# Third small expert position, direct fp32 use of some gate and up weight pieces, and an earlier fifth split for expert 0

A Trainium2 kernel in raw Bass, reviewed for correctness before it was run.

## The reference

~~~python
import jax, jax.numpy as jnp
from jax import lax
import numpy as np
D_MODEL = 1024
BATCH = 1
SEQ = 256
DEPTH = 2
N_DENSE = (DEPTH + 1) // 2
N_MOE = DEPTH // 2
MLA_HEADS = 8
MLA_NOPE = 64
MLA_ROPE = 32
MLA_QK = MLA_NOPE + MLA_ROPE
MLA_V = 64
MLA_Q_RANK = D_MODEL // 4
MLA_KV_RANK = D_MODEL // 4
ROPE_BASE = 10000.0
Q_BLOCK = 128
GLA_HEADS = 4
GLA_DK = 64
GLA_DV = 128
GLA_GATE_RANK = 16
GLA_TAU = 16.0
GLA_CHUNK = 16
POOL_WINDOWS = (2, 4, 8, 16)
POOL_GROUP = 128
POOL_WIDTH = 4 * POOL_GROUP
N_BRANCH = 3
BRANCH_WIDTH = 512
D_FF = 2816
N_EXPERTS = 8
TOP_K = 2
D_EXPERT = 1408
EPS = 1e-6
IN_SPLITS = (MLA_Q_RANK, MLA_KV_RANK, MLA_ROPE,
             GLA_HEADS * GLA_DK, GLA_HEADS * GLA_DK, GLA_HEADS * GLA_DV, GLA_GATE_RANK, GLA_HEADS * GLA_DV,
             POOL_WIDTH, N_BRANCH * D_MODEL)
D_IN = sum(IN_SPLITS)
kernel_name = 'hybrid_mla_gla_pool_gated_moe'
def rms_norm(x, g):
    xf = x.astype(jnp.float32)
    y = xf * lax.rsqrt(jnp.mean(xf * xf, axis=-1, keepdims=True) + EPS)
    return (y * g.astype(jnp.float32)).astype(x.dtype)
def rope(x, positions):
    half = x.shape[-1] // 2
    inv_freq = ROPE_BASE ** (-jnp.arange(half, dtype=jnp.float32) / half)
    ang = positions.astype(jnp.float32)[..., None] * inv_freq
    cos = jnp.cos(ang)[:, :, None, :]
    sin = jnp.sin(ang)[:, :, None, :]
    xf = x.astype(jnp.float32)
    x1, x2 = xf[..., :half], xf[..., half:]
    return jnp.concatenate([x1 * cos - x2 * sin, x2 * cos + x1 * sin], axis=-1).astype(x.dtype)
def causal_block_attention(q, k, v):
    B, S, H, Dq = q.shape
    nb = S // Q_BLOCK
    scale = Dq ** -0.5
    key_pos = jnp.arange(S)
    q_blocks = q.reshape(B, nb, Q_BLOCK, H, Dq).transpose(1, 0, 2, 3, 4)
    def one_block(args):
        i, qb = args
        s = jnp.einsum('bqhd,bkhd->bhqk', qb, k, preferred_element_type=jnp.float32) * scale
        q_pos = i * Q_BLOCK + jnp.arange(Q_BLOCK)
        s = jnp.where(key_pos[None, :] <= q_pos[:, None], s, -jnp.inf)
        p = jax.nn.softmax(s, axis=-1).astype(v.dtype)
        return jnp.einsum('bhqk,bkhv->bqhv', p, v)
    o = lax.map(one_block, (jnp.arange(nb), q_blocks))
    return o.transpose(1, 0, 2, 3, 4).reshape(B, S, H, v.shape[-1])
def mla_branch(c_q, c_kv, k_rope, positions, g_cq, w_uq, g_ckv, w_ukv, g_qk_q, g_qk_k):
    B, S, _ = c_q.shape
    q = (rms_norm(c_q, g_cq) @ w_uq).reshape(B, S, MLA_HEADS, MLA_QK)
    kv = (rms_norm(c_kv, g_ckv) @ w_ukv).reshape(B, S, MLA_HEADS, MLA_NOPE + MLA_V)
    k_nope, v = kv[..., :MLA_NOPE], kv[..., MLA_NOPE:]
    k_r = jnp.broadcast_to(k_rope[:, :, None, :], (B, S, MLA_HEADS, MLA_ROPE))
    k = jnp.concatenate([k_nope, k_r], axis=-1)
    q = rms_norm(q, g_qk_q)
    k = rms_norm(k, g_qk_k)
    q = jnp.concatenate([q[..., :MLA_NOPE], rope(q[..., MLA_NOPE:], positions)], axis=-1)
    k = jnp.concatenate([k[..., :MLA_NOPE], rope(k[..., MLA_NOPE:], positions)], axis=-1)
    o = causal_block_attention(q, k, v)
    return o.reshape(B, S, MLA_HEADS * MLA_V)
def gla_branch(q, k, v, gate_lr, out_gate, w_gate_up, b_gate, g_out):
    B, S, _ = q.shape
    N, C, H = S // GLA_CHUNK, GLA_CHUNK, GLA_HEADS
    f32 = jnp.float32
    log_a = jax.nn.log_sigmoid((gate_lr @ w_gate_up + b_gate).astype(f32)) / GLA_TAU
    qc = q.astype(f32).reshape(B, N, C, H, GLA_DK) * (GLA_DK ** -0.5)
    kc = k.astype(f32).reshape(B, N, C, H, GLA_DK)
    vc = v.astype(f32).reshape(B, N, C, H, GLA_DV)
    bc = jnp.cumsum(log_a.reshape(B, N, C, H, GLA_DK), axis=2)
    causal = jnp.tril(jnp.ones((C, C), dtype=bool))[None, None, :, :, None, None]
    diff = bc[:, :, :, None] - bc[:, :, None, :]
    decay = jnp.exp(jnp.where(causal, diff, -jnp.inf))
    attn = jnp.einsum('bnijhd,bnjhd->bnhij', qc[:, :, :, None] * decay, kc)
    o_intra = jnp.einsum('bnhij,bnjhv->bnihv', attn, vc)
    b_last = bc[:, :, -1]
    q_dec = qc * jnp.exp(bc)
    k_dec = kc * jnp.exp(b_last[:, :, None] - bc)
    a_last = jnp.exp(b_last)
    def step(state, xs):
        qd, kd, vv, al = xs
        o = jnp.einsum('bihd,bhdv->bihv', qd, state)
        state = al[..., None] * state + jnp.einsum('bjhd,bjhv->bhdv', kd, vv)
        return state, o
    xs = (jnp.moveaxis(q_dec, 1, 0), jnp.moveaxis(k_dec, 1, 0), jnp.moveaxis(vc, 1, 0), jnp.moveaxis(a_last, 1, 0))
    state0 = jnp.zeros((B, H, GLA_DK, GLA_DV), f32)
    _, o_inter = lax.scan(step, state0, xs)
    o = o_intra + jnp.moveaxis(o_inter, 0, 1)
    o = rms_norm(o.reshape(B, S, H, GLA_DV), g_out).astype(q.dtype)
    o = o * jax.nn.silu(out_gate.reshape(B, S, H, GLA_DV))
    return o.reshape(B, S, H * GLA_DV)
def pool_branch(u, w_pool, pool_scale):
    B, S, _ = u.shape
    uf = u.astype(jnp.float32).reshape(B, S, len(POOL_WINDOWS), POOL_GROUP)
    cs = jnp.cumsum(uf, axis=1)
    t1 = jnp.arange(1, S + 1, dtype=jnp.float32)
    outs = []
    for gi, w in enumerate(POOL_WINDOWS):
        c = cs[:, :, gi]
        c_shift = jnp.pad(c, ((0, 0), (w, 0), (0, 0)))[:, :S]
        mean = (c - c_shift) / jnp.minimum(t1, w)[None, :, None]
        outs.append(mean - uf[:, :, gi])
    pooled = jnp.stack(outs, axis=2).astype(u.dtype)
    y = jnp.einsum('bsgc,gcd->bsgd', pooled, w_pool).reshape(B, S, POOL_WIDTH)
    return y * pool_scale
def swiglu(h, w_gate, w_up, w_down):
    return (jax.nn.silu(h @ w_gate) * (h @ w_up)) @ w_down
def moe_ffn(h, w_router, w_e_gate, w_e_up, w_e_down):
    logits = jnp.einsum('bsd,de->bse', h, w_router, preferred_element_type=jnp.float32)
    top_vals, top_idx = lax.top_k(logits, TOP_K)
    top_w = jax.nn.softmax(top_vals, axis=-1)
    combine = jnp.sum(jax.nn.one_hot(top_idx, N_EXPERTS, dtype=jnp.float32) * top_w[..., None], axis=-2)
    combine = combine.astype(h.dtype)
    y = jnp.zeros_like(h)
    for e in range(N_EXPERTS):
        y = y + combine[..., e:e + 1] * swiglu(h, w_e_gate[e], w_e_up[e], w_e_down[e])
    return y
def setup_inputs(seed: int = 0) -> dict:
    key = jax.random.key(seed)
    ks = jax.random.split(key, 32)
    f32 = jnp.float32
    def w(k, shape, fan_in):
        return jax.random.normal(k, shape, f32) * fan_in ** -0.5
    def gain(k, shape):
        return 1.0 + 0.05 * jax.random.normal(k, shape, f32)
    x = jax.random.normal(ks[0], (BATCH, SEQ, D_MODEL), f32)
    offset = jax.random.randint(ks[1], (BATCH, 1), 0, 1024, dtype=jnp.int32)
    positions = jnp.arange(SEQ, dtype=jnp.int32)[None, :] + offset
    return {
        'x': x,
        'positions': positions,
        'g_mix': gain(ks[2], (DEPTH, D_MODEL)),
        'w_in': w(ks[3], (DEPTH, D_MODEL, D_IN), D_MODEL),
        'g_cq': gain(ks[4], (DEPTH, MLA_Q_RANK)),
        'w_uq': w(ks[5], (DEPTH, MLA_Q_RANK, MLA_HEADS * MLA_QK), MLA_Q_RANK),
        'g_ckv': gain(ks[6], (DEPTH, MLA_KV_RANK)),
        'w_ukv': w(ks[7], (DEPTH, MLA_KV_RANK, MLA_HEADS * (MLA_NOPE + MLA_V)), MLA_KV_RANK),
        'g_qk_q': gain(ks[8], (DEPTH, MLA_QK)),
        'g_qk_k': gain(ks[9], (DEPTH, MLA_QK)),
        'w_gla_gate_up': w(ks[10], (DEPTH, GLA_GATE_RANK, GLA_HEADS * GLA_DK), GLA_GATE_RANK),
        'b_gla_gate': 0.1 * jax.random.normal(ks[11], (DEPTH, GLA_HEADS * GLA_DK), f32),
        'g_gla_out': gain(ks[12], (DEPTH, GLA_DV)),
        'w_pool': w(ks[13], (DEPTH, len(POOL_WINDOWS), POOL_GROUP, POOL_GROUP), POOL_GROUP),
        'pool_scale': gain(ks[14], (DEPTH, POOL_WIDTH)),
        'w_branch': w(ks[15], (DEPTH, N_BRANCH, BRANCH_WIDTH, D_MODEL), BRANCH_WIDTH),
        'w_out': w(ks[16], (DEPTH, D_MODEL, D_MODEL), D_MODEL),
        'g_ffn': gain(ks[17], (DEPTH, D_MODEL)),
        'w_ffn_gate': w(ks[18], (N_DENSE, D_MODEL, D_FF), D_MODEL),
        'w_ffn_up': w(ks[19], (N_DENSE, D_MODEL, D_FF), D_MODEL),
        'w_ffn_down': w(ks[20], (N_DENSE, D_FF, D_MODEL), D_FF),
        'w_router': w(ks[21], (N_MOE, D_MODEL, N_EXPERTS), D_MODEL),
        'w_exp_gate': w(ks[22], (N_MOE, N_EXPERTS, D_MODEL, D_EXPERT), D_MODEL),
        'w_exp_up': w(ks[23], (N_MOE, N_EXPERTS, D_MODEL, D_EXPERT), D_MODEL),
        'w_exp_down': w(ks[24], (N_MOE, N_EXPERTS, D_EXPERT, D_MODEL), D_EXPERT),
    }
def reference(x, positions, g_mix, w_in, g_cq, w_uq, g_ckv, w_ukv, g_qk_q, g_qk_k, w_gla_gate_up, b_gla_gate,
              g_gla_out, w_pool, pool_scale, w_branch, w_out, g_ffn, w_ffn_gate, w_ffn_up, w_ffn_down,
              w_router, w_exp_gate, w_exp_up, w_exp_down):
    B, S, _ = x.shape
    split_points = np.cumsum(IN_SPLITS)[:-1].tolist()
    for layer in range(DEPTH):
        h = rms_norm(x, g_mix[layer])
        proj = h @ w_in[layer]
        (c_q, c_kv, k_rope, gla_q, gla_k, gla_v, gla_lr, gla_og, u_pool, gate_logits) = jnp.split(proj, split_points, axis=-1)
        y_a = mla_branch(c_q, c_kv, k_rope, positions, g_cq[layer], w_uq[layer], g_ckv[layer], w_ukv[layer],
                         g_qk_q[layer], g_qk_k[layer])
        y_b = gla_branch(gla_q, gla_k, gla_v, gla_lr, gla_og, w_gla_gate_up[layer], b_gla_gate[layer], g_gla_out[layer])
        y_c = pool_branch(u_pool, w_pool[layer], pool_scale[layer])
        ys = jnp.stack([y_a, y_b, y_c], axis=2)
        y_d = jnp.einsum('bsnc,ncd->bsnd', ys, w_branch[layer])
        gates = jax.nn.sigmoid(gate_logits.astype(jnp.float32).reshape(B, S, N_BRANCH, D_MODEL)).astype(x.dtype)
        merged = jnp.sum(gates * y_d, axis=2)
        x = x + merged @ w_out[layer]
        h = rms_norm(x, g_ffn[layer])
        i = layer // 2
        if layer % 2 == 0:
            x = x + swiglu(h, w_ffn_gate[i], w_ffn_up[i], w_ffn_down[i])
        else:
            x = x + moe_ffn(h, w_router[i], w_exp_gate[i], w_exp_up[i], w_exp_down[i])
    return x
_drawn_inputs = setup_inputs
def setup_inputs(seed=0):
    import zlib
    import numpy as np
    out = dict(_drawn_inputs(seed))
    spreads = {}
    factors = {'g_cq': 3.548, 'g_ckv': 2.795, 'g_qk_q': 4.46, 'g_qk_k': 4.525}
    for name, (base, spread) in spreads.items():
        noise = np.random.default_rng([zlib.crc32(name.encode()), seed]).standard_normal(out[name].shape)
        drawn = base * np.exp(spread * noise) if base else spread * noise
        out[name] = __import__('jax').numpy.asarray(drawn.astype(out[name].dtype))
    for name, factor in factors.items():
        out[name] = (out[name] * factor).astype(out[name].dtype)
    return out
~~~

## The kernel before

This version passed the check below.

Parts that the change does not touch are left out, as marked.

~~~python
import concourse.bass as bass
from concourse import mybir
from contextlib import ExitStack
import numpy as np
D, T, DEPTH, P = 1024, 256, 2, 128
KD = D // P
TT = T // P
H, NOPE, ROPE, DV = 8, 64, 32, 64
QK = NOPE + ROPE
HALF = ROPE // 2
RANK = D // 4
KR = RANK // P
GH, GDK, GDV, GRANK, GC = 4, 64, 128, 16, 16
TAU = 16.0
LEVELS = 8
WINDOWS = (2, 4, 8, 16)
NG = len(WINDOWS)
NBR, BW = 3, 512
KB = BW // P
DFF, NE, DE = 2816, 8, 1408
EPS = 1e-6
ROPE_BASE = 10000.0
BIG = 1024.0
NEG = -1e30
C_Q, C_KV, C_KR = 0, RANK, 2 * RANK
C_GQ = C_KR + ROPE
C_GK = C_GQ + GH * GDK
C_GV = C_GK + GH * GDK
C_LR = C_GV + GH * GDV
C_OG = C_LR + GRANK
C_U = C_OG + GH * GDV
C_G = C_U + NG * P
UF = DE
FT = UF // P
GROUPS = [(0, 3), (3, 3), (6, 3), (9, 2)]
UNIT_LOADS = ["G0", "U0", "G1", "U1", "D0", "G2", "U2", "D1", "G3", "U3", "D2", "D3"]
NDENSE = DFF // UF
CAP, FEW = 96, 64
SMALL = (3, 6)
PASSES = -(-T // FEW)
HALVES = 2 * len(UNIT_LOADS)
NSPLIT, ESPLIT = 3, 4
HALF_OF = {f"{c}{g}": 2 * UNIT_LOADS.index(f"{c}{g}") for c in "GUD" for g in range(len(GROUPS))}
DENSE_AFTER = {HALF_OF[f"U{g}"] + 1: [("gu", g)] for g in range(4)}
DENSE_AFTER.update({HALF_OF[f"G{g}"] + 1: [("gates", g)] for g in range(4)})
EGROUPS = [(0, 4), (4, 4), (8, 3)]
EDOWN = [(0, 3), (3, 3), (6, 2), (8, 3)]
EORDER = ["G0", "U0", "G1", "U1", "G2", "D0", "U2", "D1", "D2", "D3"]
EPIECES = []
# ... lines 50 to 56 left out
assert len(EPIECES) == HALVES
U_LAST = {g: max(j for j, x in enumerate(EPIECES) if x[0] == f"U{g}") for g in range(len(EGROUPS))}
EXPERT_AFTER = {U_LAST[0]: [("gu", 0)], 8: [("tr", 0)], U_LAST[1]: [("gu", 1)], 14: [("tr", 1)], 15: [("tr", 2)],
                U_LAST[2]: [("gu", 2)], 19: [("tr", 3)]}
FEW_AFTER = {2: [("fold", 0)], 4: [("folded", 0)], U_LAST[0]: [("hide", 0)], 8: [("tr", 0), ("fold", 1)], 10: [("folded", 1)],
             U_LAST[1]: [("hide", 1)], 13: [("fold", 2)], 14: [("tr", 1)], 15: [("tr", 2), ("folded", 2)], U_LAST[2]: [("hide", 2)],
             20: [("tr", 3)]}
FEW_LAG = 3
SCALES_AT, SORTED_AT = 7, 13
INFO_AFTER = 5
FIRST_ROWS_AT = 1
RW = 4
BATCHES = [(0, 2), (2, 3), (5, 3)]
FIXED = BATCHES[0][1]
BATCH_IN = {1: 1, 4: 2}
TSLOT = (0, 1, 2, 3, 4, 0, 1, 2)
BATCH_AFTER = {j: k for k, j in enumerate((6, 7, 9, 10, 12, 13, 16, 18))}
TSLOTS = 5
FIRST_ROWS = 10
LOGIT_BANKS = (6, 7)
EARLY, EARLY_PAIRS = 4, 3
LEAD_ZEROS = (3, 3, 2)
DB = 4
ROWS_DONE = NE + 1 + len(SMALL)
def expert_after(e, j):
    what = list((FEW_AFTER if e in SMALL else EXPERT_AFTER).get(j, ()))
    if e == 1 and j == INFO_AFTER:
        what.append(("info", 0))
    if e in BATCH_IN and j in BATCH_AFTER:
        what.append(("gather", BATCH_AFTER[j]))
# ... lines 87 to 100 left out
RANK_AT = [0] + [0] * (NE - 1)
# ... lines 102 to 125 left out
AUX, AUX_USES = place_aux()
# ... lines 127 to 129 left out
SLOT, NSLOT = 3072, 4
EB = P * max(n for _, n in EGROUPS)
MB = 256
PIECES = 4
PARAMS = [("g_mix", DEPTH * KD), ("g_ffn", DEPTH * KD), ("g_cq", DEPTH * KR), ("g_ckv", DEPTH * KR),
          ("b_gla_gate", DEPTH * 2), ("g_gla_out", DEPTH), ("pool_scale", DEPTH * NG),
          ("g_qk_q", DEPTH), ("g_qk_k", DEPTH)]
PCOL, NPAR = {}, 0
# ... lines 138 to 140 left out
LOADS = (["va", "vb", "cq", "ckv", "gq", "gk", "uq", "ukv", "oga", "ogb", "ua", "ub"]
         + [f"g{i}" for i in range(5)] + ["pool"] + [f"g{i}" for i in range(5, 12)]
         + ["br00", "br01", "br20", "br21", "br10", "br11"] + ["out0", "out2", "out1", "out3"])
NL = len(LOADS)
LAST_USE = {"pool": "pl1"}
W_IN = {"va": (C_GV, 256), "vb": (C_GV + 256, 272), "cq": (C_Q, 256), "ckv": (C_KV, 288), "gq": (C_GQ, 256), "gk": (C_GK, 256),
        "oga": (C_OG, 512), "ogb": (C_OG, 512), "ua": (C_U, 256), "ub": (C_U + 256, 256)}
GATE_LOADS = [f"g{i}" for i in range(12)]
BRANCH_LOADS = [f"br{n}{hf}" for n in (0, 2, 1) for hf in range(2)]
OUT_LOADS = [f"out{m}" for m in (0, 2, 1, 3)]
LATENT = {"uq": H * QK // 2, "ukv": H * (NOPE + DV) // 2}
HIGH_UNITS = 2 * PIECES + 2
SPLIT = list(W_IN) + GATE_LOADS + BRANCH_LOADS + OUT_LOADS
SPLIT_NO = {name: i for i, name in enumerate(SPLIT)}
READER = {**{x: x for x in W_IN}, "ckv": "ckv1", "ogb": "og1", "vb": "vb1", **{x: f"b{x[2]}{x[3]}1" for x in BRANCH_LOADS},
          "out2": "w01", "out3": "w11"}
HALF_K = {"oga": 0, "ogb": 1}
PIECE_WORDS = {x: KD // (2 if x in HALF_K else 1) // PIECES * W_IN[x][1] if x in W_IN else 512 for x in SPLIT}
OPEN = ["oga"] + [f"g{i}" for i in range(0, 12, 2)] + ["out0", "out1"]
USED = [PIECES if x in OPEN else PIECES - 1 for x in SPLIT]
ROUTING_KNOWN = {"logit_gap": 1, "top_inverse": 2, "order_known": 3, "passes_known": 4}
TABLES_BUILT = {"angles": 1, "windows": 2, "router_ready": 3}
SCALAR_SET = {"first_gain": 1, "gains_ready": 2, "rope_tables": 3, "top_exp": 4}
FIRST_ZEROS, MORE_ZEROS = 7, 4
assert len(UNIT_LOADS) % NSLOT == 0
def filled(segment, s):
    mixer, per = len(range(s, NL, NSLOT)), len(UNIT_LOADS) // NSLOT
    return [0, 0, mixer, NDENSE * per][segment]
def half_place(kind, j):
    if kind:
        d = EPIECES[j][0][0] == "D"
# ... lines 172 to 178 left out
NB = 6
QUADS = [f"{a}{hf}" for a in range(TT) for hf in range(2)]
HALF_MAJOR = [f"{a}{hf}" for hf in range(2) for a in range(TT)]
MIX_USES = (["hm00", "hm01", "va", "hm10", "hm11", "vb0", "vb1", "cq", "ckv0", "ckv1", "gq", "lt0", "lt1", "lr", "gk"]
# ... lines 183 to 191 left out
USES = [(L, u) for L in range(DEPTH) for u in MIX_USES]
# ... lines 193 to 202 left out
USE, MIX_END = place_uses()
def hybrid_trunk(nc, A, out):
    F32, F32R, I32, U32, BF16 = (mybir.dt.float32, mybir.dt.float32r, mybir.dt.int32, mybir.dt.uint32,
                                 mybir.dt.bfloat16)
    ALU, ACT, AX = mybir.AluOpType, mybir.ActivationFunctionType, mybir.AxisListType
    ADD, SUB, MUL, MAX, MIN = ALU.add, ALU.subtract, ALU.mult, ALU.max, ALU.min
    ctx = ExitStack()
    with ctx:
        def sb(name, shape, dt=F32):
            return ctx.enter_context(nc.sbuf_tensor(name, shape, dt))
        def over(*wanted):
            with ExitStack() as tmp:
                return [tmp.enter_context(nc.sbuf_tensor(name, shape, dt)) for name, shape, dt in wanted]
        sems = {}
        def sem(name):
            if name not in sems:
                sems[name] = ctx.enter_context(nc.semaphore(name))
# ... lines 220 to 256 left out
        PT = sb("PT", [P, 2, 3 * P])
# ... lines 258 to 261 left out
        PADW = max(WINDOWS)
# ... lines 263 to 366 left out
        PS = ctx.enter_context(nc.psum_tensor("PS", [P, 8, 512], F32))
# ... lines 368 to 377 left out
        def dense_unit(n):
            return 0, n
        def expert_unit(n):
            return 1, n
        def norm_block(w, a, c):
            return 4 * w + (a + 2 * c if w % 2 else 2 * a + c)
        def sum_no(g, t, up):
            g0, gn = GROUPS[g]
            return 2 * g0 + (gn if up else 0) + t - g0
        SUMS = {sum_no(g, t, up): (up, t) for g, (g0, gn) in enumerate(GROUPS) for t in range(g0, g0 + gn) for up in (0, 1)}
        def sum_bank(n):
            return (n + 3) % DB
        def sum_taken(eng, u, n):
            up, t = SUMS[n]
            eng.wait_ge(sem("up_added" if up else "gate_added"), FT * u + t + 1)
        def half_buffer(unit, j):
            kind, n = unit
            if kind == 0:
# ... lines 396 to 398 left out
        def split_parts(unit, j):
# ... lines 400 to 403 left out
            return w_hi_last[:, 0, 0:words], w_lo_last[:, 0, 0:words]
        def wait_hi(eng, u, j):
            b, n = half_buffer(u, j)
            eng.wait_ge(sem(f"hi_ready{b}"), n)
        def wait_lo(eng, u, j):
            b, n = half_buffer(u, j)
            eng.wait_ge(sem(f"lo_ready{b}"), n)
        def wait_used(eng, u, j):
            b, n = half_buffer(u, j)
            eng.wait_ge(sem(f"split_used{b}"), n)
        def half_words(kind, j):
            if kind:
                name, g, k0, nk = EPIECES[j]
# ... lines 417 to 420 left out
            gn = GROUPS[int(UNIT_LOADS[j // 2][1])][1]
            n = gn * D // 2
            return n, (j % 2) * n
        def by_columns(j):
            gn = EDOWN[-1][1]
            i = j // 2
            return ring[:, i % NSLOT, 0:gn * D].rearrange("p (k h c) -> p k h c", k=gn, h=2)[:, :, j % 2, :]
        def in_columns(x):
            return x.rearrange("p (k c) -> p k c", k=EDOWN[-1][1])
        def round_hi(act, u, j, kind, n, columns=False):
            b, uses = half_buffer(u, j)
            i = j // 2
            half, per, place = half_place(kind, j)
            dense_per = half_place(0, next(x for x in range(HALVES) if x // 2 % NSLOT == i % NSLOT and half_place(0, x)[0] == half))[1]
            act.wait_ge(sem(f"half_full{i % NSLOT}{half}"), 16 * (per * n + dense_per * NDENSE * kind + place + 1))
            if not isinstance(uses, int) or uses > 1:
                act.wait_ge(sem(f"split_used{b}"), uses - 1)
            if columns:
                act.activation(in_columns(split_parts(u, j)[0]), by_columns(j), ACT.Copy).then_inc(sem(f"hi_ready{b}"), 1)
                return
            words, w0 = half_words(u[0], j)
            act.activation(split_parts(u, j)[0], ring[:, i % NSLOT, w0:w0 + words], ACT.Copy)\
               .then_inc(sem(f"hi_ready{b}"), 1)
        def rest_lo(dve, u, j, columns=False):
            b, _ = half_buffer(u, j)
            wait_hi(dve, u, j)
            if columns:
                hi, lo = (in_columns(x) for x in split_parts(u, j))
                dve.tensor_tensor(lo, by_columns(j), hi.bitcast(F32), SUB).then_inc(sem(f"lo_ready{b}"), 1)
                return
            words, w0 = half_words(u[0], j)
            hi, lo = split_parts(u, j)
            dve.tensor_tensor(lo, ring[:, (j // 2) % NSLOT, w0:w0 + words], hi.bitcast(F32), SUB).then_inc(sem(f"lo_ready{b}"), 1)
        def rest_half(dve, u, j, part):
            b, _ = half_buffer(u, j)
# ... lines 456 to 460 left out
            if part:
                ins.then_inc(sem(f"lo_ready{b}"), 1)
        def wait_aux_full(eng, b, n):
            eng.wait_ge(sem(f"aux_full{b}"), n + 1)
        def wait_aux_free(eng, b, n):
            if not isinstance(n, int) or n > 0:
                eng.wait_ge(sem(f"aux_free{b}"), n)
        PER = len(UNIT_LOADS) // NSLOT
        def gate_no(L, i):
            return 2 * NBR * L + i // 2
        def piece_done(eng, L, name, p):
            x = len(SPLIT) * L + SPLIT_NO[name] - 1
            if x < 0:
# ... lines 474 to 476 left out
            if p < PIECES - 1 or last in OPEN:
                eng.wait_ge(sem("piece_used"), sum(USED) * before + sum(USED[:y]) + p + 1)
            elif last in GATE_LOADS:
                eng.wait_ge(sem("gate_full1"), gate_no(before, int(last[1:])) + 1)
            else:
                _, full, _, n = use(before, READER[last])
                eng.wait_ge(full, n + 1)
        def piece_no(L, name, p):
            return PIECES * (len(SPLIT) * L + SPLIT_NO[name]) + p
# ... lines 486 to 505 left out
        def _(sp):
# ... lines 507 to 522 left out
            def mixer_load(L, name):
# ... lines 524 to 564 left out
                else:
                    kh, c = divmod(int(name[3]), 2)
                    put(A["w_out"][L, kh * 512:(kh + 1) * 512, c * 512:(c + 1) * 512], 512)
            def unit_loads(kind, wg, wu, wd, x, uo):
                wg, wu, wd = wg[x], wu[x], wd[x]
                for i, name in enumerate(UNIT_LOADS):
# ... lines 571 to 579 left out
                    for half in range(2):
                        dst = ring[:, s, half * words:(half + 1) * words]
                        if name[0] == "D":
                            if half:
                                src = wd[g0 * P:(g0 + gn) * P, :].rearrange("(k p) c -> p k c", p=P)
                                dst = ring[:, s, 0:gn * D].rearrange("p (k c) -> p k c", k=gn)
                                sp.dma_start(dst, src).then_inc(sem(f"half_full{s}0"), 16)
                        else:
                            w = wg if name[0] == "G" else wu
                            rows = slice(half * D // 2, (half + 1) * D // 2)
                            src = w[rows, g0 * P:(g0 + gn) * P].rearrange("(k p) c -> p k c", p=P)
                            sp.dma_start(dst.rearrange("p (k c) -> p k c", k=KD // 2), src).then_inc(sem(f"half_full{s}{half}"), 16)
            def expert_loads(wg, wu, wd, x, uo, again=False):
                wg, wu, wd = wg[x], wu[x], wd[x]
                for j, (name, g, k0, nk) in enumerate(EPIECES):
                    down = name[0] == "D"
                    if down and j % 2:
                        continue
                    s, half = j // 2 % NSLOT, j % 2
                    of = j + 1 if down else j
                    if of >= 2 * NSLOT:
                        wait_lo(sp, (1, uo), of - 2 * NSLOT)
                    elif isinstance(uo, int) and uo == 0:
                        mixer_read(1, LOADS[max(x for x in range(NL) if x % NSLOT == s)])
                    else:
                        before = HALVES - 2 * NSLOT + of
                        wait_lo(sp, (1, uo - 1), before | 1 if again and EPIECES[before][0] == EORDER[-1] else before)
                    words, w0 = half_words(1, j)
                    if down:
                        g0, gn = EDOWN[g]
                        src = wd[g0 * P:(g0 + gn) * P, :].rearrange("(k p) c -> p k c", p=P)
                        dst = ring[:, s, 0:gn * (SLOT // gn)].rearrange("p (k c) -> p k c", k=gn)[:, :, 0:D]
                    else:
# ... lines 613 to 615 left out
                        dst = ring[:, s, w0:w0 + words].rearrange("p (k c) -> p k c", k=nk)
                    sp.dma_start(dst, src).then_inc(sem(f"half_full{s}{half}"), 16)
            for i, name in enumerate(LOADS):
                mixer_load(0, name)
                if i == 0:
                    sp.dma_start(x_tok[:, 1, :], x_rows[:, 1, :]).then_inc(sem("x_in1"), 16)
                if i == 1:
                    sp.wait_ge(sem("cleared"), 2)
                    for pname, n in PARAMS[1:]:
                        r0 = PCOL[pname]
                        wide = QK if pname in ("g_qk_q", "g_qk_k") else P
                        src = A[pname] if wide == QK else A[pname].rearrange("l (k p) -> (l k) p", p=P)
                        sp.dma_start(ring[r0:r0 + n, NSLOT - 1, 0:wide], src).then_inc(sem("params_in"), 16)
                    sp.wait_ge(sem("rows_cleared"), 1)
                    sp.dma_start(wgu[0:GRANK, :, :], A["w_gla_gate_up"].rearrange("l r c -> r l c")).then_inc(sem("gu_in"), 16)
# ... lines 631 to 639 left out
            fg = A["w_ffn_gate"][0].rearrange("k (u c) -> u k c", c=UF)
            fu = A["w_ffn_up"][0].rearrange("k (u c) -> u k c", c=UF)
            fd = A["w_ffn_down"][0].rearrange("(u k) c -> u k c", k=UF)
            unit_loads(0, fg, fu, fd, 0, 0)
            with sp.Fori(1, NDENSE) as i:
                unit_loads(0, fg, fu, fd, i, i)
            for name in LOADS:
                mixer_load(1, name)
            eg, eu, ed = A["w_exp_gate"][0], A["w_exp_up"][0], A["w_exp_down"][0]
            expert_loads(eg, eu, ed, 0, 0)
            for e in range(1, FIXED):
                expert_loads(eg, eu, ed, e, e)
            def expert_in(e):
                return sp.value_load(order[0:1, e:e + 1], min_val=0, max_val=NE - 1)
            sp.wait_ge(sem("routing_known"), ROUTING_KNOWN["order_known"])
            for e in range(FIXED, NE):
                expert_loads(eg, eu, ed, expert_in(e), e)
            sp.wait_ge(sem("routing_known"), ROUTING_KNOWN["passes_known"])
            npass = sp.value_load(npi[0:1, 0:1], min_val=1, max_val=PASSES)
            with sp.If(npass > 1):
                with sp.Fori(1, npass) as r:
                    for e in range(NE):
                        expert_loads(eg, eu, ed, expert_in(e) if e >= FIXED else e, r * NE + e, again=True)
        @block.tensor
        def _(pe):
            def begin(L, name):
                bank, full, free, n = use(L, name)
                if n >= 1:
                    pe.wait_ge(free, n)
                return bank, full
            def weights(L, name):
                s, r = slot_of(L, name)
# ... lines 672 to 763 left out
            IDLE_BANK = USE[(-1, "par")][0]
# ... lines 765 to 767 left out
            pe.wait_ge(sem("first_gain_in"), 16)
            pe.transpose(PS[:, 6, 0:KD], ring[0:KD, NSLOT - 1, 0:P], ident[0:KD, 0:KD]).then_inc(sem("first_gain_full"), 1)
            def parameters():
                pe.wait_ge(sem("params_in"), 16 * (len(PARAMS) - 1))
                bank, full = begin(-1, "par")
                pe.transpose(bank[:, 0:NPAR], ring[0:NPAR, NSLOT - 1, 0:P], ident[0:NPAR, 0:NPAR]).then_inc(full, 1)
            def mixer(L):
                if L == 0:
# ... lines 776 to 1012 left out
            def used(mm, u, j):
                mm.then_inc(sem(f"split_used{half_buffer(u, j)[0]}"), 1)
            def parts(u, j):
                wait_hi(pe, u, j)
# ... lines 1017 to 1021 left out
                return hi, lo
            def dense(u, first=False):
                def three(dst, whi, wlo, xhi, xlo, start, stop):
                    pe.matmul(dst, whi, xhi, start=start, stop=False, skip_group_check=True)
# ... lines 1026 to 1036 left out
                for j in range(HALVES):
# ... lines 1038 to 1058 left out
                    else:
                        up = name[0] == "U"
                        for t in range(g0, g0 + gn):
# ... lines 1062 to 1077 left out
                            if j % 2 == 1 and t < g0 + gn - 1:
                                mm.then_inc(sem("ups_full" if up else "gates_full"), 1)
                            if first and j == 0 and t == g0:
                                turn_h(0, "hf", 1, 1)
# ... lines 1082 to 1112 left out
            LAST_BANK = LOGIT_BANKS[1]
            pe.wait_ge(sem("constants"), 1 + HALF + 3 + 1)
            pe.wait_ge(sem("msel_ready"), 1)
            pe.matmul(rank_of[1], ones[:, :], msel[:, 0, :], start=True, stop=False, skip_group_check=True)
            pe.matmul(rank_of[0], tri, msel[:, 0, :], start=False, stop=True, skip_group_check=True).then_inc(sem("rank_full"), 1)
            zeros(LEAD_ZEROS[0], idle_bank)
            turn_h(1, "hf", 1, 1)
# ... lines 1120 to 1143 left out
            pe.wait_ge(sem("msel_ready"), 2)
            pe.matmul(rank_of[1], tri, msel[:, 1, :], start=False, stop=True, skip_group_check=True).then_inc(sem("rank_full"), 1)
            zeros(LEAD_ZEROS[2], LAST_BANK)
            def gather(r, batch, k):
# ... lines 1148 to 1169 left out
            def turn(r, e, n, g):
                b, uses = aux_use(r, "tr", e, g)
                g0, gn = EDOWN[g]
                of = [next(x for x, (t0, tn) in enumerate(EGROUPS) if t0 <= t < t0 + tn) for t in range(g0, g0 + gn)]
                pe.wait_ge(sem("hide_ready"), len(EGROUPS) * n + of[-1] + 1)
                wait_aux_free(pe, b, uses)
                for i in range(gn):
# ... lines 1177 to 1200 left out
            def expert(r, e, n):
# ... lines 1202 to 1221 left out
                for batch, (e0, _) in enumerate(BATCHES):
                    if e == e0 and batch:
                        gathered(batch, KD - 1)
                hTe_hi, hTe_lo = hTe[:, TSLOT[e], 0, :, :], hTe[:, TSLOT[e], 1, :, :]
                hTe_few = few_tokens(e)
                for j in range(HALVES):
                    name, g, k0, nk = EPIECES[j]
                    g0, gn = (EDOWN if name[0] == "D" else EGROUPS)[g]
                    last = e == NE - 1 and name == EORDER[-1]
                    if not last:
                        hi, lo = parts(expert_unit(n), j)
                    if e == 0 and name == "G0":
                        first_gathered(r, -(-(k0 + nk) // 2))
                    if name[0] == "D":
                        if j % 2 == 0:
                            b, uses = aux_use(r, "tr", e, g)
                            wait_aux_free(pe, b, uses + 1)
                        if name == "D0" and j % 2 == 0 and not (isinstance(n, int) and n == 0):
                            pe.wait_ge(sem("first_ready"), n)
# ... lines 1241 to 1250 left out
                            if e in SMALL:
                                mm = two(PS[:, 6 + c, :], hdT_few[:, t, :, :], hi[:, w], lo[:, w], t == 0, t == FT - 1)
                                continue
                            mm = three(PS[0:CAP, 6 + c, :], hdT_hi[:, t, :], hdT_lo[:, t, :], hi[:, w], lo[:, w],
                                       t == 0, t == FT - 1)
                    else:
                        up = name[0] == "U"
                        if k0 == 0 and not up and (g == 2 or not (isinstance(n, int) and n == 0)):
                            pe.wait_ge(sem("hide_ready"), len(EGROUPS) * n + {0: 0, 1: -1, 2: 1}[g])
                        for k in range(nk):
                            kt = k0 + k
                            if e in SMALL:
                                mm = two(PS[:, 2 * (g % 2) + up, 0:gn * P], hTe_few[:, kt, :, :], hi[:, k, :], lo[:, k, :],
                                         kt == 0, kt == KD - 1)
                                continue
                            mm = three(PS[0:CAP, 2 * (g % 2) + up, 0:gn * P], hTe_hi[:, kt, :], hTe_lo[:, kt, :],
                                       hi[:, k, :], lo[:, k, :], kt == 0, kt == KD - 1)
                    used(mm, expert_unit(n), j)
                    if e == 0 and j == 3:
                        row_scales(r)
                        if isinstance(r, int):
# ... lines 1272 to 1299 left out
        def _(pool):
            step = Chain(pool, sem("pool_step"))
            pool.memset(zb[:], 0.0).then_inc(sem("cleared"), 1)
            pool.memset(ring[:, NSLOT - 1, 0:P], 0.0).then_inc(sem("cleared"), 1)
            for t, v in ((ident, 0.0), (ones, 1.0), (eps, EPS)):
                pool.memset(t[:], v).then_inc(sem("pool_step"), 1)
# ... lines 1306 to 1357 left out
            for L in range(DEPTH):
# ... lines 1359 to 1381 left out
                W = PADW + T
# ... lines 1383 to 1466 left out
        def _(act):
# ... lines 1468 to 1493 left out
            FIRST, LAST = range(PIECES - 1), [PIECES - 1]
# ... lines 1495 to 1500 left out
            def load_gain(w):
                act.dma_start(gain, A[("g_mix", "g_ffn")[w % 2]][w // 2:w // 2 + 1, :].broadcast_to([P, D])).then_inc(sem("gain_in"), 16)
            def squared(w, a):
                if w == 0:
                    act.wait_ge(sem(f"x_in{a}"), 16)
# ... lines 1506 to 1533 left out
            def mixer(L):
# ... lines 1535 to 1749 left out
                else:
                    squared(w + 1, 0)
            def dense(u, first=False):
                def gate_up(g):
                    g0, gn = GROUPS[g]
# ... lines 1755 to 1792 left out
            def rows_out(r, e, n):
# ... lines 1794 to 1799 left out
                rows = rows_of(e)
                wait_used(act, expert_unit(n), HALVES - 1 if e < NE - 1 else HALVES - 2)
                act.activation(ye[0:rows, e % 2, 0:512], PS[0:rows, 6, :], ACT.Copy, scale=rw[0:rows, e:e + 1]).then_inc(sem("first_ready"), 1)
                if e in SMALL:
                    act.activation(ye[:, e % 2, 512:1024], PS[:, 7, :], ACT.Copy, scale=rw[:, e:e + 1]).then_inc(sem("second_ready"), 1)
            def fold(r, e, n, g):
                x = fold_no(r, e, g)
                wait_used(act, expert_unit(n), max(j for j, y in enumerate(EPIECES) if y[0] == f"G{g}"))
                if isinstance(x, int) and x == 0:
                    act.wait_ge(sem("residual_out"), 16 * TT)
# ... lines 1810 to 1813 left out
                words = EGROUPS[g][1] * P
                act.activation(folds[:, g % 2, 0:words], PS[:, 2 * (g % 2), 0:words], ACT.Copy).then_inc(sem("fold_full"), 1)
            def gate_high(r, e, n, g):
                g0, gn = EGROUPS[g]
# ... lines 1818 to 1823 left out
                else:
                    wait_used(act, expert_unit(n), U_LAST[g])
                if g or not (isinstance(n, int) and n == 0):
                    act.wait_ge(sem("hide_ready"), len(EGROUPS) * n + g)
# ... lines 1828 to 1830 left out
            def expert(r, e, n):
                for j in range(HALVES + 1):
# ... lines 1833 to 1842 left out
                            wait_aux_full(act, b, uses)
                            turned_rows = PS[:, 4 + b, 0:gn * slots_of(e)].rearrange("p (k c) -> p k c", k=gn)
                            if e in SMALL:
                                act.activation(hdT_few[:, g0:g0 + gn, 0, :], turned_rows, ACT.Copy)\
                                   .then_inc(sem("hdT_hi_ready"), 1)
                                continue
                            act.activation(hdT_hi[:, g0:g0 + gn, :], turned_rows, ACT.Copy).then_inc(sem("hdT_hi_ready"), 1)
                        elif what == "gather":
                            tokens(r, BATCH_IN[e], g)
                    if j < HALVES and not (j < EARLY and isinstance(n, int) and n == 0):
                        round_hi(act, expert_unit(n), j, 1, n, e == NE - 1 and EPIECES[j][0] == EORDER[-1])
            def one_pass(r):
                n = r * NE
                for pair in range(KD // 2):
                    first_tokens(r, pair)
                if isinstance(r, int):
                    for j in range(NSPLIT, EARLY):
                        round_hi(act, expert_unit(0), j, 1, 0)
                    squared(2 * DEPTH - 1, 1), roots(2 * DEPTH - 1)
                    act.activation(rsm[:, 10:11], eps[:, 0:1], ACT.Exp)
                    act.wait_ge(sem("rn_set"), 2 * DEPTH)
                    act.activation(rsp[:, :, 0], inv_rms(2 * DEPTH - 1), ACT.Copy).then_inc(sem("rsp_ready"), 1)
                    act.wait_ge(sem("routing_known"), ROUTING_KNOWN["logit_gap"])
                    act.activation(rsm[:, 2:4], rsm[:, 0:2], ACT.Exp).then_inc(sem("scalar_set"), 1)
                    act.activation(warmth, eps[:, 0:1], ACT.Silu)
                for e in range(NE):
                    expert(r, e, n + e)
                rows_out(r, NE - 1, n + NE - 1)
# ... lines 1871 to 1877 left out
        def _(dve):
# ... lines 1879 to 1890 left out
            def angles(js):
                TWO_PI = 2 * np.pi
# ... lines 1893 to 1942 left out
            def latent_inverse(L):
# ... lines 1944 to 1952 left out
                ins.then_inc(free, 1)
            def turn_rope(x, tmp, by_cos, by_sin, last):
                for s in range(2):
                    ins = dve.tensor_tensor(tmp[..., s * HALF:(s + 1) * HALF], x[..., (1 - s) * HALF:(2 - s) * HALF],
# ... lines 1957 to 2000 left out
            FIRST, LAST = range(PIECES - 1), [PIECES - 1]
# ... lines 2002 to 2006 left out
            def mixer(L):
# ... lines 2008 to 2020 left out
                if L:
                    gained(w, 0, 0), gained(w, 0, 1)
                    low(w, 0, 0), low(w, 0, 1)
                    wait_used(dve, dense_unit(NDENSE - 1), HALVES - 1)
                    x_dense(1, 0), gained(w, 1, 0), x_dense(1, 1), gained(w, 1, 1)
                else:
# ... lines 2027 to 2342 left out
                else:
                    chosen(1), placed(1), selected(1, *BATCHES[0], pos)
                    token_low(1, 1)
            def dense(u, first=False):
                def sum_full(g, t, up):
                    if t < GROUPS[g][1] - 1:
                        dve.wait_ge(sem("ups_full" if up else "gates_full"),
                                    (FT - len(GROUPS)) * u + sum(x[1] - 1 for x in GROUPS[:g]) + t + 1)
                    else:
                        wait_used(dve, dense_unit(u), HALF_OF[f"{'GU'[up]}{g}"] + 1)
                    return PS[:, sum_bank(sum_no(g, GROUPS[g][0] + t, up)), :].rearrange("p (s t) -> p t s", s=2)
                def gates(g):
# ... lines 2355 to 2423 left out
            def rows_out(r, e, n):
# ... lines 2425 to 2430 left out
                rows = rows_of(e)
                wait_used(dve, expert_unit(n), HALVES - 1)
                dve.tensor_scalar(ye[0:rows, e % 2, 512:1024], PS[0:rows, 7, :], rw[0:rows, e:e + 1], None, MUL)\
                   .then_inc(sem("second_ready"), 1)
# ... lines 2435 to 2450 left out
            def expert(r, e, n):
                for j in range(HALVES + 1):
# ... lines 2453 to 2468 left out
                    for what, g in expert_after(e, j - lag(e)):
                        if what in ("gu", "hide"):
                            g0, gn = EGROUPS[g]
                            dve.wait_ge(sem("sile_ready"), len(EGROUPS) * n + g + 1)
                            if what == "hide":
                                wait_used(dve, expert_unit(n), U_LAST[g])
                            rows = rows_of(e)
                            dve.tensor_tensor(hide[0:rows, g % 2, 0:gn * P], sile[0:rows, 0:gn * P],
# ... lines 2477 to 2483 left out
                                dve.tensor_tensor(hdT_few[:, g0:g0 + gn, 1, :], turned_rows,
                                                  hdT_few[:, g0:g0 + gn, 0, :].bitcast(F32), SUB).then_inc(sem(f"aux_free{b}"), 1)
                                continue
                            dve.tensor_tensor(hdT_lo[:, g0:g0 + gn, :], turned_rows,
                                              hdT_hi[:, g0:g0 + gn, :].bitcast(F32), SUB).then_inc(sem(f"aux_free{b}"), 1)
                        elif what == "info":
                            row_info(r)
                        elif what == "gather":
                            tokens(r, BATCH_IN[e], g)
                    if j < HALVES and not (j < EARLY and isinstance(n, int) and n == 0):
                        rest_lo(dve, expert_unit(n), j, e == NE - 1 and EPIECES[j][0] == EORDER[-1])
            def sorted_places():
                dve.wait_ge(sem("totals_full"), 1)
                dve.wait_ge(sem("constants"), 1 + HALF + 3 + 1)
                step(dve.tensor_copy(counts, PS[:, LOGIT_BANKS[1], NE:2 * NE]))
                step(dve.tensor_tensor(key, counts, key_off, ADD))
                step(dve.tensor_tensor(smaller, key.unsqueeze(1).broadcast_to([P, NE, NE]), key.unsqueeze(2).broadcast_to([P, NE, NE]),
                                       ALU.is_lt))
                step(dve.tensor_reduce(size_rank, smaller, AX.X, ADD))
# ... lines 2503 to 2507 left out
                dve.tensor_tensor(twin, ident[:, 0:FEW], ident[:, FEW:P], ADD)
                dve.tensor_copy(order[:, FIXED:NE], expert_at[:, FIXED:NE]).then_inc(sem("routing_known"), 1)
            def sorted_selected(r, a):
                where = pos_placed if isinstance(r, int) else pos_left
# ... lines 2512 to 2515 left out
                    dve.wait_ge(sem("pos_step"), r + 1)
            def scales(r):
                dve.wait_ge(sem("rsl_full"), r + 1)
                dve.tensor_reduce(rsl[0:CAP, 0:FIXED], PS[0:CAP, 6, 0:2 * FIXED].rearrange("p (e s) -> p e s", s=2), AX.X, ADD)\
                   .then_inc(sem("rsl_ready"), 1)
            def most_rows():
                step(dve.tensor_tensor(rsm[:, 0:2], rt8[:, :, 1], rt8[:, :, 0], SUB))
                inverse(2 * DEPTH - 1)
                dve.tensor_tensor(rsm[:, 0:2], rsm[:, 0:2], inv_rms(2 * DEPTH - 1), MUL).then_inc(sem("routing_known"), 1)
                dve.wait_ge(sem("rsp_ready"), 1)
                dve.tensor_tensor(rsp[:, :, 1], inv_rms(2 * DEPTH - 1), rsp[:, :, 0].bitcast(F32), SUB).then_inc(sem("rsp_ready"), 1)
            def top_inverse():
                dve.wait_ge(sem("scalar_set"), SCALAR_SET["top_exp"])
                step(dve.tensor_scalar(rsm[:, 4:6], rsm[:, 2:4], 1.0, None, ADD))
                dve.reciprocal(rsm[:, 4:6], rsm[:, 4:6]).then_inc(sem("routing_known"), 1)
            def passes():
                step(dve.tensor_tensor(key, counts_placed, weight_at, MUL))
                step(dve.tensor_reduce(rsm[:, 8:9], key, AX.X, MAX))
                step(dve.tensor_scalar(rsm[:, 9:10], rsm[:, 8:9], float(CAP), 1.0, ALU.is_gt, ADD))
# ... lines 2535 to 2550 left out
            def one_pass(r):
                n = r * NE
                e0, ne = BATCHES[0]
                if not isinstance(r, int):
                    for a in range(TT):
                        selected(a, e0, ne, pos_left)
                for pair in range(KD // 2):
                    first_tokens(r, pair)
                if isinstance(r, int):
                    for j in range(2, EARLY):
                        rest_lo(dve, (1, 0), j)
                    most_rows()
                for e in range(NE):
                    expert(r, e, n + e)
                    if e == 1 and isinstance(r, int):
                        passes()
                rows_out(r, NE - 1, n + NE - 1)
            one_pass(0)
            dve.wait_ge(sem("routing_known"), ROUTING_KNOWN["passes_known"])
# ... lines 2570 to 2573 left out
class Chain:
    def __init__(self, eng, sem):
        self.eng, self.sem, self.n = eng, sem, 0
    def __call__(self, ins):
# ... lines 2578 to 2580 left out
    def wait(self):
        self.eng.wait_ge(self.sem, self.n)
_INS = ["x", "positions", "g_mix", "w_in", "g_cq", "w_uq", "g_ckv", "w_ukv", "g_qk_q", "g_qk_k", "w_gla_gate_up",
        "b_gla_gate", "g_gla_out", "w_pool", "pool_scale", "w_branch", "w_out", "g_ffn", "w_ffn_gate", "w_ffn_up",
        "w_ffn_down", "w_router", "w_exp_gate", "w_exp_up", "w_exp_down"]
def kernel(**inputs):
# ... lines 2587 to 2592 left out
    for name in _INS:
        a = _np.ascontiguousarray(inputs[name])
        arrays[f"in_{name}_dram"] = a
        aps[name] = nc.dram_tensor(f"in_{name}_dram", a.shape, _mybir.dt.from_np(a.dtype), kind="ExternalInput").ap()
    out = nc.dram_tensor("out_dram", (1, T, D), _mybir.dt.float32, kind="ExternalOutput").ap()
# ... lines 2598 to 2601 left out
~~~

## The change

The change gives positions 2, 4 and 6 the 64-row treatment instead of 3 and 6, and moves the third token gather from expert 4 to expert 3. In the first pass, the middle piece of G0, U0, G1 and U1 of each small expert is multiplied straight from the load ring as plain fp32. That saves the Scalar and Vector engines the hi/lo split, and the tensor engine keeps the piece semaphores in step. Expert 0's fifth piece is also split earlier, inside the routing arithmetic.

~~~diff
--- before.py
+++ after.py
@@ -35,9 +35,9 @@
 GROUPS = [(0, 3), (3, 3), (6, 3), (9, 2)]
 UNIT_LOADS = ["G0", "U0", "G1", "U1", "D0", "G2", "U2", "D1", "G3", "U3", "D2", "D3"]
 NDENSE = DFF // UF
 CAP, FEW = 96, 64
-SMALL = (3, 6)
+SMALL = (2, 4, 6)
 PASSES = -(-T // FEW)
 HALVES = 2 * len(UNIT_LOADS)
 NSPLIT, ESPLIT = 3, 4
 HALF_OF = {f"{c}{g}": 2 * UNIT_LOADS.index(f"{c}{g}") for c in "GUD" for g in range(len(GROUPS))}
@@ -62,20 +62,23 @@
              U_LAST[1]: [("hide", 1)], 13: [("fold", 2)], 14: [("tr", 1)], 15: [("tr", 2), ("folded", 2)], U_LAST[2]: [("hide", 2)],
              20: [("tr", 3)]}
 FEW_LAG = 3
 SCALES_AT, SORTED_AT = 7, 13
+WHOLE = (1, 4, 7, 10)
+def as_stored(n, e, j):
+    return isinstance(n, int) and e in SMALL and j in WHOLE
 INFO_AFTER = 5
 FIRST_ROWS_AT = 1
 RW = 4
 BATCHES = [(0, 2), (2, 3), (5, 3)]
 FIXED = BATCHES[0][1]
-BATCH_IN = {1: 1, 4: 2}
+BATCH_IN = {1: 1, 3: 2}
 TSLOT = (0, 1, 2, 3, 4, 0, 1, 2)
 BATCH_AFTER = {j: k for k, j in enumerate((6, 7, 9, 10, 12, 13, 16, 18))}
 TSLOTS = 5
 FIRST_ROWS = 10
 LOGIT_BANKS = (6, 7)
-EARLY, EARLY_PAIRS = 4, 3
+EARLY, EARLY_PAIRS = 5, 3
 LEAD_ZEROS = (3, 3, 2)
 DB = 4
 ROWS_DONE = NE + 1 + len(SMALL)
 def expert_after(e, j):
@@ -426,14 +429,17 @@
             i = j // 2
             return ring[:, i % NSLOT, 0:gn * D].rearrange("p (k h c) -> p k h c", k=gn, h=2)[:, :, j % 2, :]
         def in_columns(x):
             return x.rearrange("p (k c) -> p k c", k=EDOWN[-1][1])
+        def wait_landed(eng, j, kind, n):
+            i = j // 2
+            half, per, place = half_place(kind, j)
+            dense_per = half_place(0, next(x for x in range(HALVES) if x // 2 % NSLOT == i % NSLOT and half_place(0, x)[0] == half))[1]
+            eng.wait_ge(sem(f"half_full{i % NSLOT}{half}"), 16 * (per * n + dense_per * NDENSE * kind + place + 1))
         def round_hi(act, u, j, kind, n, columns=False):
             b, uses = half_buffer(u, j)
             i = j // 2
-            half, per, place = half_place(kind, j)
-            dense_per = half_place(0, next(x for x in range(HALVES) if x // 2 % NSLOT == i % NSLOT and half_place(0, x)[0] == half))[1]
-            act.wait_ge(sem(f"half_full{i % NSLOT}{half}"), 16 * (per * n + dense_per * NDENSE * kind + place + 1))
+            wait_landed(act, j, kind, n)
             if not isinstance(uses, int) or uses > 1:
                 act.wait_ge(sem(f"split_used{b}"), uses - 1)
             if columns:
                 act.activation(in_columns(split_parts(u, j)[0]), by_columns(j), ACT.Copy).then_inc(sem(f"hi_ready{b}"), 1)
@@ -588,18 +594,22 @@
                             w = wg if name[0] == "G" else wu
                             rows = slice(half * D // 2, (half + 1) * D // 2)
                             src = w[rows, g0 * P:(g0 + gn) * P].rearrange("(k p) c -> p k c", p=P)
                             sp.dma_start(dst.rearrange("p (k c) -> p k c", k=KD // 2), src).then_inc(sem(f"half_full{s}{half}"), 16)
-            def expert_loads(wg, wu, wd, x, uo, again=False):
+            def expert_loads(wg, wu, wd, x, uo, e, again=False):
                 wg, wu, wd = wg[x], wu[x], wd[x]
                 for j, (name, g, k0, nk) in enumerate(EPIECES):
                     down = name[0] == "D"
                     if down and j % 2:
                         continue
                     s, half = j // 2 % NSLOT, j % 2
                     of = j + 1 if down else j
                     if of >= 2 * NSLOT:
-                        wait_lo(sp, (1, uo), of - 2 * NSLOT)
+                        for gone in range(j - 2 * NSLOT, of - 2 * NSLOT + 1):
+                            if as_stored(uo, e, gone):
+                                wait_used(sp, (1, uo), gone)
+                            elif gone == of - 2 * NSLOT or as_stored(uo, e, gone + 1):
+                                wait_lo(sp, (1, uo), gone)
                     elif isinstance(uo, int) and uo == 0:
                         mixer_read(1, LOADS[max(x for x in range(NL) if x % NSLOT == s)])
                     else:
                         before = HALVES - 2 * NSLOT + of
@@ -645,22 +655,22 @@
                 unit_loads(0, fg, fu, fd, i, i)
             for name in LOADS:
                 mixer_load(1, name)
             eg, eu, ed = A["w_exp_gate"][0], A["w_exp_up"][0], A["w_exp_down"][0]
-            expert_loads(eg, eu, ed, 0, 0)
+            expert_loads(eg, eu, ed, 0, 0, 0)
             for e in range(1, FIXED):
-                expert_loads(eg, eu, ed, e, e)
+                expert_loads(eg, eu, ed, e, e, e)
             def expert_in(e):
                 return sp.value_load(order[0:1, e:e + 1], min_val=0, max_val=NE - 1)
             sp.wait_ge(sem("routing_known"), ROUTING_KNOWN["order_known"])
             for e in range(FIXED, NE):
-                expert_loads(eg, eu, ed, expert_in(e), e)
+                expert_loads(eg, eu, ed, expert_in(e), e, e)
             sp.wait_ge(sem("routing_known"), ROUTING_KNOWN["passes_known"])
             npass = sp.value_load(npi[0:1, 0:1], min_val=1, max_val=PASSES)
             with sp.If(npass > 1):
                 with sp.Fori(1, npass) as r:
                     for e in range(NE):
-                        expert_loads(eg, eu, ed, expert_in(e) if e >= FIXED else e, r * NE + e, again=True)
+                        expert_loads(eg, eu, ed, expert_in(e) if e >= FIXED else e, r * NE + e, e, again=True)
         @block.tensor
         def _(pe):
             def begin(L, name):
                 bank, full, free, n = use(L, name)
@@ -1227,9 +1237,9 @@
                 for j in range(HALVES):
                     name, g, k0, nk = EPIECES[j]
                     g0, gn = (EDOWN if name[0] == "D" else EGROUPS)[g]
                     last = e == NE - 1 and name == EORDER[-1]
-                    if not last:
+                    if not last and not as_stored(n, e, j):
                         hi, lo = parts(expert_unit(n), j)
                     if e == 0 and name == "G0":
                         first_gathered(r, -(-(k0 + nk) // 2))
                     if name[0] == "D":
@@ -1256,10 +1266,21 @@
                     else:
                         up = name[0] == "U"
                         if k0 == 0 and not up and (g == 2 or not (isinstance(n, int) and n == 0)):
                             pe.wait_ge(sem("hide_ready"), len(EGROUPS) * n + {0: 0, 1: -1, 2: 1}[g])
+                        if as_stored(n, e, j):
+                            wait_landed(pe, j, 1, n)
+                            b, _ = half_buffer(expert_unit(n), j)
+                            words, w0 = half_words(1, j)
+                            stored = ring[:, j // 2 % NSLOT, w0:w0 + words].rearrange("p (k c) -> p k c", k=nk)
                         for k in range(nk):
                             kt = k0 + k
+                            if as_stored(n, e, j):
+                                mm = pe.matmul(PS[:, 2 * (g % 2) + up, 0:gn * P], hTe_few[:, kt, :, :].bitcast(F32), stored[:, k, :],
+                                               start=kt == 0, stop=False)
+                                if k < nk - 1:
+                                    mm.then_inc(sem((f"hi_ready{b}", f"lo_ready{b}")[k]), 1)
+                                continue
                             if e in SMALL:
                                 mm = two(PS[:, 2 * (g % 2) + up, 0:gn * P], hTe_few[:, kt, :, :], hi[:, k, :], lo[:, k, :],
                                          kt == 0, kt == KD - 1)
                                 continue
@@ -1848,18 +1869,19 @@
                                 continue
                             act.activation(hdT_hi[:, g0:g0 + gn, :], turned_rows, ACT.Copy).then_inc(sem("hdT_hi_ready"), 1)
                         elif what == "gather":
                             tokens(r, BATCH_IN[e], g)
-                    if j < HALVES and not (j < EARLY and isinstance(n, int) and n == 0):
+                    if j < HALVES and not as_stored(n, e, j) and not (j < EARLY and isinstance(n, int) and n == 0):
                         round_hi(act, expert_unit(n), j, 1, n, e == NE - 1 and EPIECES[j][0] == EORDER[-1])
             def one_pass(r):
                 n = r * NE
                 for pair in range(KD // 2):
                     first_tokens(r, pair)
                 if isinstance(r, int):
-                    for j in range(NSPLIT, EARLY):
+                    round_hi(act, expert_unit(0), NSPLIT, 1, 0)
+                    squared(2 * DEPTH - 1, 1), roots(2 * DEPTH - 1)
+                    for j in range(NSPLIT + 1, EARLY):
                         round_hi(act, expert_unit(0), j, 1, 0)
-                    squared(2 * DEPTH - 1, 1), roots(2 * DEPTH - 1)
                     act.activation(rsm[:, 10:11], eps[:, 0:1], ACT.Exp)
                     act.wait_ge(sem("rn_set"), 2 * DEPTH)
                     act.activation(rsp[:, :, 0], inv_rms(2 * DEPTH - 1), ACT.Copy).then_inc(sem("rsp_ready"), 1)
                     act.wait_ge(sem("routing_known"), ROUTING_KNOWN["logit_gap"])
@@ -2489,9 +2511,9 @@
                         elif what == "info":
                             row_info(r)
                         elif what == "gather":
                             tokens(r, BATCH_IN[e], g)
-                    if j < HALVES and not (j < EARLY and isinstance(n, int) and n == 0):
+                    if j < HALVES and not as_stored(n, e, j) and not (j < EARLY and isinstance(n, int) and n == 0):
                         rest_lo(dve, expert_unit(n), j, e == NE - 1 and EPIECES[j][0] == EORDER[-1])
             def sorted_places():
                 dve.wait_ge(sem("totals_full"), 1)
                 dve.wait_ge(sem("constants"), 1 + HALF + 3 + 1)
@@ -2521,8 +2543,10 @@
             def most_rows():
                 step(dve.tensor_tensor(rsm[:, 0:2], rt8[:, :, 1], rt8[:, :, 0], SUB))
                 inverse(2 * DEPTH - 1)
                 dve.tensor_tensor(rsm[:, 0:2], rsm[:, 0:2], inv_rms(2 * DEPTH - 1), MUL).then_inc(sem("routing_known"), 1)
+                for j in range(ESPLIT, EARLY):
+                    rest_lo(dve, (1, 0), j)
                 dve.wait_ge(sem("rsp_ready"), 1)
                 dve.tensor_tensor(rsp[:, :, 1], inv_rms(2 * DEPTH - 1), rsp[:, :, 0].bitcast(F32), SUB).then_inc(sem("rsp_ready"), 1)
             def top_inverse():
                 dve.wait_ge(sem("scalar_set"), SCALAR_SET["top_exp"])
@@ -2556,9 +2580,9 @@
                         selected(a, e0, ne, pos_left)
                 for pair in range(KD // 2):
                     first_tokens(r, pair)
                 if isinstance(r, int):
-                    for j in range(2, EARLY):
+                    for j in range(2, ESPLIT):
                         rest_lo(dve, (1, 0), j)
                     most_rows()
                 for e in range(NE):
                     expert(r, e, n + e)
~~~

## The check

The check is the build for the chip, then a run in the instruction-level simulator with its race detector on. The run must end, and the outputs must be finite and agree with the reference within bounds. The ways it can end:

A. it passes
B. a data race: two accesses to the same memory (SBUF, PSUM or DRAM) that nothing orders, a PSUM bank conflict among them
C. a semaphore race: a wait that different increments can meet, or an increment or clear that is not ordered with a wait and can change what the wait sees
D. deadlock or hang: instructions wait on each other for ever, whether the build finds the cycle, the simulator stops, or the run times out
E. NaN or inf turns up in an output or on the way
F. wrong values: finite, but they differ from the reference by more than the check allows
G. a read of memory that was never written or still holds another tile's data, or an access out of bounds
H. the build refuses the kernel: no space, an operand or instruction that the hardware rules do not allow, or a check of the builder such as low-precision accumulation
I. the chip stops the program with an error

## The review, before the run

**Semaphore bookkeeping of the skipped splits.** This is the riskiest visible part.
- The piece order gives G0 = 0–2, U0 = 3–5, G1 = 6–8, U1 = 9–11. A half slot holds 1536 words and a k row 512, so a middle piece should have `nk` = 3.
- `if k < nk - 1: mm.then_inc(...)` then raises `hi_ready{b}` at k=0 and `lo_ready{b}` at k=1. `used(mm, ...)` raises `split_used{b}` at k=2. Each counter gets the one increment per use that it had before, so totals in later passes are unchanged.
- Before: assuming buffer j mod 4, the preceding uses are pieces 21 (of the previous expert), 0, 3 and 6. None is stored, so the tensor engine has already waited in `parts`.
- After: Scalar's next `round_hi` on that buffer waits `split_used{b}` ≥ uses-1, which comes from the k=2 matmul. Matmuls complete in program order (the Trainium skill, TensorE page), so both earlier increments precede it. Vector's next `lo_ready` follows that `hi_ready`. Increments from two engines are therefore totally ordered.

**Ring reuse.** The tensor engine now reads the ring, so a Vector `lo_ready` no longer proves a slot free.
- Piece 1 is overwritten by load 9 and piece 4 by load 12. Both get `wait_used`.
- D0 (j=14) covers 6 and 7: `wait_lo(6)`, then `wait_used(7)`.
- D1 (j=18) covers 10 and 11: `wait_used(10)`, then `wait_lo(11)`.
- The next expert's first eight loads wait on pieces 16–23, none of them stored.
- Landing is covered by `wait_landed(pe, j, 1, n)`, the same formula Scalar used.
- SP, PE, Scalar and Vector all test an integer unit number, so the dynamic pass stays on the old path everywhere.

**Deadlock from SP waiting on the tensor engine.** Load 9 needs matmul piece 1, which needs only earlier loads and split 0. Load 12 needs piece 4, load 14 piece 7, load 18 piece 10. With lag 3, `fold 0` runs at Scalar's step 5, `hide 0` at Vector's step 8, `tr 0` and `fold 1` at step 11. All come before the load they could hold up. No cycle.

**Fifth early piece.** `round_hi` of piece 4 reuses buffer 0 and waits for matmul piece 0. That piece needs splits 0 and the first tokens, all earlier on both engines. `squared`/`roots` now precede this wait, so Vector's `inverse` is served. Vector raises `logit_gap` before `rest_lo(4)`. `row_scales` sits after piece 3, so `rsp_ready` is not needed by piece 0. Both expert loops skip j < 5 for unit 0.

**Token slots.** Batch 2 fills slots 0, 1, 2 during expert 3. Their old owners are experts 0, 1, 2, whose matmuls precede the gather in tensor-engine order. Slots 3 and 4 are untouched. PE waits at e=5, after expert 3.

**PSUM and operands.** The stored matmul writes the same 128 partitions × 512 columns that piece 0 opened, with `start` false. It accumulates over set bits (the Trainium skill, PSUM page). Both operands are fp32, N is 512, and the stationary operand is the rounded pair viewed as fp32. The unsplit weight loses no precision.

**Small positions.** Patterns normal→small and small→normal already existed, as did a small expert just before a gather. All three small experts now use `ye[:, 0]`, and odd experts write only 96 rows, in `ye[:, 1]`. If a small position exceeds 64 rows, further passes handle it.

**Least trusted place.** The omitted code keyed on `SMALL` and `BATCH_IN`: `place_aux`, `tokens`, the rank-to-position mapping, and the scatter indices. Batch 1 previously had one small expert in the middle; now it has two at the ends. The shown uses, such as `e in SMALL` and `len(SMALL)`, are generic. A smaller doubt is that the new matmul has no `skip_group_check`; each gate or up group owns its bank, so a check should accept it.

Chances: A 75%, B 5%, C 4%, D 5%, E 1%, F 4%, G 2%, H 3%, I 1%.

Forecast: A

## The result

The version passed the check. It also gave the right result on a Trainium2 chip.

## Which parts matter

Each of these was run through the same check:

- the change without its part at lines 1260 to 1861 (from `for k in range(nk):`) of the kernel before: failed with a data race ("RaceCondition: Single-core race (core 0) / WRITE(w_hi) without proper synchronization with prior op READ(w_hi) which is PE instruction #4058, but this WRITE is only synchronized with PE instructions through #4057. / Prior Instruction I-6956 :  PE Matmult out=[dt.float32@PS_set:[[4096, 128], [1, 512]]] in=[dt.float32r@w_hi_set:[[4608, 128], [1, 512]], dt.float32r@hTs_set+3456:[[7680, 128], [1, 128]]] start_tensor_calc=False stop_tensor_calc=False tile_size=(128, 128) tile_position=(0, 0) ")

## Why

The riskiest edit lets the tensor engine read twelve weight pieces (four in each of three small experts) straight from the load ring. A split that four engines keep count of is then skipped.

**The tensor engine's operand and its guard belong together.** One guard skips `hi, lo = parts(expert_unit(n), j)`. A stored piece must therefore not use `hi` and `lo`, which still name the previous piece. The new branch uses `stored` and waits with `wait_landed(pe, j, 1, n)`.

The run without the part at lines 1260 to 1861 shows what happens otherwise. That part holds the direct matmul, Scalar's skip and the reordered early split, while the `parts` skip stayed.
- The race report names a PE read of `w_hi` at `hTs_set+3456`, with row pitch 7680.
- If that tensor backs `hTe`, 7680 = 5 slots × 2 × 8 × 96, so one slot is 1536 words and slot 2 begins at 3072. The remaining 384 is 3 × 128, that is `kt` = 3.
- Only expert 2 is both small and in slot 2. A `w_hi` read with no offset fits buffer 0, so it is the first row of piece 1 multiplied with piece 0's stale `hi`.
- The write is ordered only through #4057. This fits `used`, which credits piece 1's reads to piece 1's own buffer, so Scalar's wait on piece 0's buffer does not cover them.

The message does not name the write's piece. The run also removed three edits at once, so it does not show that each is needed.

**Counts.** For a stored piece the k=0 matmul raises `hi_ready`, k=1 raises `lo_ready`, and `used` raises `split_used` on k=2. Each counter gets one increment, as before. This needs `nk` = 3: with two rows `lo_ready` would stay one short and later waiters would stall (not run). If the four buffers go round in turn, Scalar's next `round_hi` on that buffer waits for `split_used`, so its increment and Vector's come after these. The piece that used the buffer before was waited for in `parts`, so its increments come before.

**Ring reuse.** `lo_ready` of a stored piece rises one matmul before its last ring read. It is therefore no longer proof that the slot is free. The load code uses `wait_used(sp, (1, uo), gone)` for stored pieces. Load 9 waits for piece 1, load 12 for piece 4, D0 for 6 and 7, and D1 for 10 and 11.

D1 is the delicate case. The old single wait would be `wait_lo` on piece 11, which follows from Scalar and Vector work and does not imply that matmul piece 10 is done. D1's load could then overwrite words still being read (not run).

**Accumulation.** `start=kt == 0, stop=False` never starts a group here, because the middle piece begins at `kt` = 3. The first piece of each gate or up group opened the same columns of the same bank, and its last piece closes them. The stationary operand is the same hi/lo pair viewed as fp32, so the later fold still adds the two 64-row halves.

**Expert 0's fifth piece.** With `EARLY` = 5, Scalar rounds pieces 3 and 4 here and Vector takes 2, 3 and then 4. Both expert loops skip `j < EARLY` for unit 0. A loop that kept the old limit would split piece 4 twice (not run). Vector raises `logit_gap` before `rest_lo(4)`.

**Token slots.** Batch 2 writes slots 0 to 2 during expert 3, after the tensor engine's matmuls of experts 0 to 2. Starting during expert 2 would reach slot 2 while that expert still reads it (not run).

**Not settled.** The evidence does not show whether the run entered the dynamic extra passes, nor how the omitted lines keyed on `SMALL` behave beyond the fact that the whole version passed.

## On a chip

A simulator pass leaves open how silicon accumulates a plain fp32 matmul between rounded-operand matmuls in one PSUM bank. For this version the reported run on a Trainium2 chip gave the right result, which closes this for the inputs that were run.

## The review in hindsight

The forecast was right. Two steps decided it: "Each counter gets the one increment per use that it had before", worked out row by row, and "a Vector `lo_ready` no longer proves a slot free", followed by the list of which load waits for which piece. The second could not have been settled by counting alone, since it needed the difference between `wait_lo` and `wait_used` for D1.

One gap remains. The review checked the skipped split and the new matmul separately. It did not say that skipping `parts` leaves `hi` and `lo` naming the previous piece, so the guard is safe only with the `continue` that avoids them. The race in the run with a part left out fits that dependence.

The doubt about omitted code keyed on `SMALL` was reasonable and is closed only by the passing run. The doubt about the missing `skip_group_check` is closed the same way.

## What to carry to other kernels

When a stage of a pipeline is bypassed, check that the consumer stops using the bypassed stage's buffers in the same edit as it stops waiting for them; the race in the run with a part left out fits such a stale buffer. Then list every semaphore the stage used to raise, find who raises it now, and ask whether it still means what its waiters assume. Matmuls complete in program order (the Trainium skill, TensorE page), so increments attached to successive matmuls can keep the bypassed stage's counters in step, but only the last one shows that the reads are over.
